# A change to a kernel

A Trainium2 kernel in Tile for eight cores. Each change is traced through the code before it is run; then its result is given, and at the end why.

## The inputs

From the reference program:

~~~python
D_MODEL = 2048
BATCH = 1
SEQ = 512
DEPTH = 1
N_META = 16
CHUNK = 64
N_HEADS_A = 8
HEAD_DIM_K = 128
HEAD_DIM_V = 128
QK_DIM = N_HEADS_A * HEAD_DIM_K
V_DIM = N_HEADS_A * HEAD_DIM_V
CONV_K = 4
POOL_WINDOWS = (2, 4, 8, 16)
N_POOL_GROUPS = 4
POOL_GROUP_DIM = 256
POOL_DIM = N_POOL_GROUPS * POOL_GROUP_DIM
FFN_DIM = -(-(8 * D_MODEL) // (3 * 256)) * 256
RMS_EPS = 1e-6
L2_EPS = 1e-6
IN_SIZES = (QK_DIM, QK_DIM, V_DIM, V_DIM, N_HEADS_A, N_HEADS_A, POOL_DIM, D_MODEL, D_MODEL)
IN_DIM = QK_DIM * 2 + V_DIM * 2 + N_HEADS_A * 2 + POOL_DIM + D_MODEL * 2
kernel_name = 'hybrid_gated_deltanet_multiscale_pool_block'
_drawn_inputs = setup_float32
def setup_float32(seed: int = 0) -> dict:
    key = jax.random.key(0)
    ks = jax.random.split(key, 20)
    f32 = jnp.float32
    nrm = lambda k, shape, scale: jax.random.normal(k, shape, f32) * scale
    gain = lambda k, shape: 1.0 + 0.02 * jax.random.normal(k, shape, f32)
    dt_init = jnp.exp(jax.random.uniform(ks[5], (DEPTH, N_HEADS_A), f32, np.log(1e-3), np.log(1e-1)))
    return {
        'x': nrm(ks[0], (BATCH, SEQ, D_MODEL), 1.0),
        'meta_tokens': nrm(ks[1], (N_META, D_MODEL), 1.0),
        'norm_mix_w': gain(ks[2], (DEPTH, D_MODEL)),
        'w_in': nrm(ks[3], (DEPTH, D_MODEL, IN_DIM), D_MODEL ** -0.5),
        'conv_w': nrm(ks[4], (DEPTH, CONV_K, 2 * QK_DIM + V_DIM), CONV_K ** -0.5),
        'a_log': jnp.log(jax.random.uniform(ks[6], (DEPTH, N_HEADS_A), f32, 1.0, 16.0)),
        'dt_bias': dt_init + jnp.log(-jnp.expm1(-dt_init)),
        'o_norm_w': gain(ks[7], (DEPTH, HEAD_DIM_V)),
        'w_proj_a': nrm(ks[8], (DEPTH, V_DIM, D_MODEL), V_DIM ** -0.5),
        'pool_w': nrm(ks[9], (DEPTH, N_POOL_GROUPS, POOL_GROUP_DIM, POOL_GROUP_DIM), POOL_GROUP_DIM ** -0.5),
        'pool_scale': gain(ks[10], (DEPTH, POOL_DIM)),
        'w_proj_b': nrm(ks[11], (DEPTH, POOL_DIM, D_MODEL), POOL_DIM ** -0.5),
        'w_out': nrm(ks[12], (DEPTH, D_MODEL, D_MODEL), D_MODEL ** -0.5),
        'norm_ffn_w': gain(ks[13], (DEPTH, D_MODEL)),
        'w_ffn_gate': nrm(ks[14], (DEPTH, D_MODEL, FFN_DIM), D_MODEL ** -0.5),
        'w_ffn_up': nrm(ks[15], (DEPTH, D_MODEL, FFN_DIM), D_MODEL ** -0.5),
        'w_ffn_down': nrm(ks[16], (DEPTH, FFN_DIM, D_MODEL), FFN_DIM ** -0.5),
        'norm_final_w': gain(ks[17], (D_MODEL,)),
    }
def setup_float32(seed=0):
    import zlib
    import numpy as np
    out = dict(_drawn_inputs(seed))
    spreads = {}
    factors = {'norm_mix_w': 3.821,
     'o_norm_w': 27.66,
     'pool_scale': 22.708,
     'norm_ffn_w': 14.935,
     'norm_final_w': 7.997}
    for name, (base, spread) in spreads.items():
        noise = np.random.default_rng([zlib.crc32(name.encode()), seed]).standard_normal(out[name].shape)
        drawn = base * np.exp(spread * noise) if base else spread * noise
        out[name] = __import__('jax').numpy.asarray(drawn.astype(out[name].dtype))
    for name, factor in factors.items():
        out[name] = (out[name] * factor).astype(out[name].dtype)
    return out
def setup_inputs():
    return {k: jnp.asarray(v).astype(jnp.bfloat16) for k, v in setup_float32(0).items()}
~~~

## The kernel

This version passes the check below. Parts that the changes do not touch are left out, as marked.

~~~python
import numpy as np
import ml_dtypes
import concourse.bass as bass
from concourse import mybir
BF = mybir.dt.bfloat16
F32 = mybir.dt.float32
OP = mybir.AluOpType
AF = mybir.ActivationFunctionType
ET = mybir.EngineType
GROUPS = [list(range(8))]
C3 = ("core_a", "core_b", "hbm")
def input_shard_spec():
# ... lines 13 to 27 left out
def _consts():
# ... lines 29 to 33 left out
    for l in range(7):
        b = 1 << l
        masks.append(((i // (2 * b) == j // (2 * b)) & ((i // b) % 2 == 1) & ((j // b) % 2 == 0)).astype(np.float32))
# ... lines 37 to 39 left out
    cb = np.stack([ident, np.ones((128, 128), np.float32)] + masks + [mt, ms], axis=1).astype(bf)
    cf = np.stack([up, mt, ms, ident, np.ones((128, 128), np.float32)], axis=1).astype(np.float32)
# ... lines 42 to 44 left out
    for g in range(4):
        win = 2 << g
        pw[g, :, 0] = ((s <= t) & (t - s < win)) / win - (s == t)
        pw[g, :, 1] = ((t + 128 - s) < win) / win
        sm = np.arange(16)[:, None]
        pw[g, :16, 2] = ((t + 16 - sm) < win) / win
    return cb, cf, pw.astype(bf)
def _spec():
    t = {}
    def a(name, shape, dt, b, d):
        t[name] = (shape, dt, b, d)
    a("cb", [11, 128], BF, 0, 9)
    a("cf", [5, 128], F32, 0, 8)
    a("epst", [4], F32, 0, 9)
    a("xm", [2048], BF, 0, 3)
    a("sq", [2048], BF, 0, 0)
    a("ss", [4], F32, 0, 0)
# ... lines 62 to 85 stand in the diff
    a("onw", [1], BF, 1, 5)
    a("adt", [2], BF, 0, 3)
    a("nfw", [2], BF, 1, 7)
    a("nff", [2], F32, 1, 7)
# ... lines 90 to 96 left out
    a("w_dt", [4, 256], BF, 7, 9)
    for n in "kqv":
        a("pre" + n, [531], BF, 0, 4)
    a("kT", [528], BF, 2, 5)
# ... lines 101 to 108 stand in the diff
    for n in ("af",):
        a(n, [2], F32, 1, 3)
    a("nega", [1], F32, 1, 3)
    for n in ("t1", "t2", "gg", "beta", "gc", "gl", "eg", "ekd", "egl", "beg", "nke", "r2", "br2", "rr"):
# ... lines 113 to 127 left out
    a("vb", [4, 128], BF, 3, 5)
    a("vbm", [128], BF, 3, 5)
# ... lines 130 to 134 left out
    for l in range(2):
        for g in range(2):
            a(f"RT{g}{l}", [2, 2, 128], BF, 4, 5)
            a(f"X{g}{l}", [2, 128], BF, 4, 4)
        a(f"RTm{l}", [2, 1, 16], BF, 4, 5)
        a(f"Xm{l}", [1, 16], BF, 4, 4)
# ... lines 141 to 151 stand in the diff
        a(f"S32{c}", [128], F32, 5, 5)
        a(f"Sb{c}", [128], BF, 5, 5)
        a(f"vn{c}", [128], BF, 5, 5)
    a("nw", [4, 128], BF, 5, 5)
    for h in range(2):
        a(f"so{h}", [256], BF, 5, 5)
# ... lines 158 to 164 stand in the diff
            a(f"mg{h}{ct}", [256], BF, 6, 7)
            a(f"mall{h}{ct}", [8, 256], BF, 5, 7)
            a(f"hw{h}{ct}", [256], BF, 7, 8)
            a(f"hall{h}{ct}", [8, 256], BF, 6, 8)
# ... lines 169 to 206 left out
def kernel(tc, ins, outs):
# ... lines 208 to 210 left out
    cb_d = nc.inline_tensor(cb_np, name="cbconst")
    cf_d = nc.inline_tensor(cf_np, name="cfconst")
    pw_d = nc.inline_tensor(pw_np, name="pwconst")
    V, S, P, G, SY = nc.vector, nc.scalar, nc.tensor, nc.gpsimd, nc.sync
# ... lines 215 to 222 left out
    ):
        tiles = {}
        def T(name, parts=128):
            if name not in tiles:
                shape, dt, b, d = spec[name]
                tiles[name] = pool.tile([parts] + shape, dt, offset=offs_[name], name="t_" + name)
            return tiles[name]
        def ps(shape, tag, dt=F32):
            nb = {"a": 3, "b": 2, "c": 2, "d": 1}[tag]
            return psum.tile(shape, dt, tag=tag, bufs=nb, name="ps" + tag)
        def mm(o, l, r, st, sp):
            return P.matmul(o, lhsT=l, rhs=r, start=st, stop=sp)
        def after(inst, dep):
            tc.add_manual_dep(inst.ins, dep.ins.name, SYNC, reason="queue order")
            return inst
# ... lines 238 to 346 stand in the diff
        t1, t2, gg, beta = T("t1"), T("t2"), T("gg"), T("beta")
        V.tensor_scalar(t1[:], ab[:, :, 1], af[:, 1:2], None, op0=OP.add)
        S.activation(t2[:], t1[:], AF.Abs)
        S.activation(t2[:], t2[:], AF.Exp, scale=-1.0)
        S.activation(t2[:], t2[:], AF.Ln, bias=1.0)
        V.scalar_tensor_tensor(t1[:], t1[:], 0.0, t2[:], op0=OP.max, op1=OP.add)
        V.tensor_scalar(gg[:], t1[:], nega[:], -1.0, op0=OP.mult, op1=OP.mult)
        S.activation(beta[:], ab[:, :, 0], AF.Exp, scale=-1.0)
        gB = T("gB")
# ... lines 356 to 364 stand in the diff
                r = mm(p[:], w[:, kt], hnk(kt), kt == 0, kt == 15)
            return r
# ... lines 367 to 372 stand in the diff
        pgb = ps([128, 4, 128], "c")
        for c in range(4):
            mm(pgb[:, c], gB[:, c], cf[:, 0], True, True)
        gc, gl = T("gc"), T("gl")
# ... lines 377 to 380 left out
        S.copy(gbs[:], pgb[:])
        dT, dS, dSm = T("dT"), T("dS"), T("dSm", 16)
        V.scalar_tensor_tensor(dSm[:], pgc[0:16, 128:144], gc[0:16, 4:5], cb[0:16, 10, 0:16], op0=OP.subtract, op1=OP.add)
        for c in range(4):
            V.scalar_tensor_tensor(dS[:, c], pgb[:, c], gc[:, c:c + 1], cb[:, 10], op0=OP.subtract, op1=OP.add)
        G.tensor_tensor(dT[:], gbs[:], gc[:, 0:4].unsqueeze(2).to_broadcast([128, 4, 128]), op=OP.subtract)
        G.tensor_tensor(dT[:], dT[:], cb[:, 9:10].to_broadcast([128, 4, 128]), op=OP.add)
        DS, DT, DSm, egb = T("DS"), T("DT"), T("DSm", 16), T("egb")
# ... lines 389 to 395 stand in the diff
        S.activation(DSm[:], dSm[:], AF.Exp, scale=-1.0)
        S.activation(DS[:], dS[:], AF.Exp, scale=-1.0)
# ... lines 398 to 409 stand in the diff
        part(pq, w_q, 0)
        kT, qT, vt, vm = T("kT"), T("qT"), T("vt"), T("vm", 16)
        pc = ps([128, 512], "b")
        for j in range(4):
            mm(pc[:], dg[:, 4 + j], pre["k"][:, 16 + j:528 + j], j == 0, j == 3)
        for j in range(4):
            mm(pmeta[:, 3], dg[:, 4 + j], pre["k"][:, j:16 + j], j == 0, j == 3)
        S.activation(kT[:, 0:16], pmeta[:, 3], AF.Silu)
        S.activation(kT[:, 16:528], pc[:], AF.Silu)
        for i in range(2):
            S.activation(tg[:, i], tg[:, i], AF.Tanh, scale=0.5)
        sk, sqq = T("sk"), T("sqq")
        V.tensor_tensor(sk[:], kT[:], kT[:], op=OP.mult)
        part(pq, w_q, 1)
        part(pq, w_q, 2)
        q_last = part(pq, w_q, 3)
# ... lines 426 to 428 left out
        after(SY.dma_start(out=poolw[:], in_=ins["pool_w"][0, 0].rearrange("(k p) n -> p k n", p=128)), q_last)
        SY.dma_start(out=pscale[:], in_=ins["pool_scale"][0].rearrange("(p o) -> p o", o=1))
        SY.dma_start(out=onw[:], in_=ins["o_norm_w"][0].rearrange("(p o) -> p o", o=1))
        SY.dma_start(out=nfw[:], in_=ins["norm_ffn_w"][0].rearrange("(k p) -> p k", p=128))
        SY.dma_start(out=wfin[:], in_=ins["norm_final_w"][:].partition_broadcast(128))
        w_a, w_b, w_o = T("w_a"), T("w_b"), T("w_o")
        SY.dma_start(out=w_b[:], in_=ins["w_proj_b"][0].rearrange("(k p) n -> p k n", p=128))
# ... lines 436 to 444 stand in the diff
        for c in range(4):
            mm(pgr[:, c], kx[c], kx[c], True, True)
        pgrm = ps([128, 512], "c")
        mm(pgrm[0:16, 0:16], kT[:, 0:16], kT[:, 0:16], True, True)
        for c in range(4):
            mm(pgrm[:, 16 + c:17 + c], sk[:, 16 + 128 * c:144 + 128 * c], ones[:, 0:1], True, True)
        mm(pgrm[0:16, 20:21], sk[:, 0:16], ones[:, 0:1], True, True)
        nke, r2, br2, rr = T("nke"), T("r2"), T("br2"), T("rr")
        G.memset(nke[:, 4:5], 1.0)
        V.tensor_scalar(nke[:, 0:4], pgrm[:, 16:20], 1e-6, None, op0=OP.add)
# ... lines 455 to 460 stand in the diff
        def offmask(l, eng):
            t = T(f"off{l % 4}")
            eng.tensor_tensor(t[:], A[:], cb[:, 2 + l:3 + l, :].to_broadcast([128, 4, 128]), op=OP.mult)
            return t
        def offmask_m(l):
            t = T(f"offm{l}", 16)
            G.tensor_tensor(t[:], Am[:].unsqueeze(1), cb[0:16, 2 + l:3 + l, 0:16], op=OP.mult)
            return t
# ... lines 469 to 490 stand in the diff
                    queue.pop(0)()
        def add(f, *a):
# ... lines 493 to 499 stand in the diff
                hold["cq"] = ps([128, 512], "a")
            mm(hold["cq"][:], dg[:, j], pre["q"][:, 16 + j:528 + j], j == 0, j == 3)
            if j == 3:
                S.activation(qT[:], hold["cq"][:], AF.Silu)
                V.scalar_tensor_tensor(sqq[:], qT[:], 16384e-6, qT[:], op0=OP.mult, op1=OP.mult)
                G.tensor_tensor(qd[:], qT[:], egb[:], op=OP.mult)
        def unit_v(kt):
            if kt == 0:
                hold["v"] = ps([128, 512], "a")
# ... lines 509 to 515 stand in the diff
                hold["cv"] = ps([128, 4, 128], "a")
            for j in range(4):
# ... lines 518 to 556 stand in the diff
            pzb = ps([128, 512], "a")
            for k in range(2):
                mm(pzb[:], poolw[:, k], pair[:, k], k == 0, k == 1)
            V.tensor_scalar(zb[:], pzb[:], psf[:], None, op0=OP.mult)
            cc.remote_dma_broadcast_einops(zball[:], zb[:], remote_sem=cc.sems[1], repeat="R p f -> S p R f")
            cc.wait_inc(cc.sems[1], 16, acquire=[zball[:]])
        def unit_z(kt):
            if kt == 0:
                hold["z"] = ps([128, 512], "a")
# ... lines 566 to 582 stand in the diff
            if r == 0:
                ybp[ct] = ps([128, 512], "a")
            mm(ybp[ct][:], w_b[:, r, 128 * ct:128 * ct + 128], zball[:, r], r == 0, r == 7)
        for kt in range(16):
            add(unit_v, kt)
            if kt == 4:
                add(evac_q)
        for j in range(4):
            add(conv_q, j)
        for kt in range(16):
# ... lines 593 to 610 stand in the diff
        def ibc(n, p):
            return cb[0:p, 0:1, 0:p].to_broadcast([p, n, p])
        def xstep(l, o, RT, n, p, tag, nm):
            px = ps([p, n, p], tag)
            for c in range(n):
                mm(px[:, c], o[c], cb[0:p, 0, 0:p] if l == 0 else RT[:, 0, c], True, True)
            X = T(f"X{nm}{l % 2}", p) if l else None
            if l:
                if p == 16:
                    V.tensor_copy(X[:], px[:])
                else:
                    S.copy(X[:], px[:])
            return px, X
        def rstep(l, o, RT, px, X, n, p, tag, nm, last):
# ... lines 625 to 631 left out
            for c in range(n):
                mm(pr[:, 0, c], RT[:, 1, c], X[:, c], True, True)
                if not last:
                    mm(pr[:, 1, c], X[:, c], RT[:, 1, c], True, True)
            V.tensor_tensor(new[:, 0:m], RT[:, 0:m], pr[:], op=OP.subtract)
            return new
        RT = [None, None]
        RTm = None
# ... lines 640 to 653 stand in the diff
                fill(2)
            if l >= 3:
                xm_ = xstep(l - 3, [offm[l - 3][:, 0]], RTm, 1, 16, "d", "m")
            for g in range(2):
                RT[g] = rstep(l, off[l][:, 2 * g:2 * g + 2], RT[g], xs[g][0], xs[g][1], 2, 128, "c", str(g), l == 6)
                fill(2)
            if l >= 3:
                RTm = rstep(l - 3, offm[l - 3][:], RTm, xm_[0], xm_[1], 1, 16, "d", "m", l == 6)
            if l + 3 < 7:
                off[l + 3] = offmask(l + 3, G)
            if l == 0:
                V.tensor_scalar(kdm[:], ptr[0:16, 4], ekd[0:16, 4:5], None, op0=OP.mult)
                V.tensor_tensor(kbg[:], ptr[:, 0:4], beg[:, 0:4].unsqueeze(2).to_broadcast([128, 4, 128]), op=OP.mult)
                V.tensor_tensor(kd[:], ptr[:, 0:4], ekd[:, 0:4].unsqueeze(2).to_broadcast([128, 4, 128]), op=OP.mult)
            if l == 4:
                ppt = ps([128, 4, 128], "b")
# ... lines 670 to 682 stand in the diff
            mm(pnw[:, c], kbg[:, c], Rf(c), True, True)
        pvm = ps([128, 512], "d")
        mm(pvm[0:16, 0:128], RTm[:, 0, 0], vbm[:], True, True)
        vnm = T("vnm", 16)
        V.tensor_copy(vnm[:], pvm[0:16, 0:128])
        V.tensor_scalar(nw[:], pnw[:], -1.0, None, op0=OP.mult)
        pS1 = ps([128, 128], "d")
        mm(pS1[:], kdm[:], vnm[:], True, True)
# ... lines 691 to 697 stand in the diff
            for cl in range(2):
                c = 2 * hf + cl
                pvn = ps([128, 128], "c")
                mm(pvn[:], Rf(c), vb[:, c], True, False)
# ... lines 702 to 705 left out
                fill(2)
                if c < 3:
# ... lines 708 to 710 left out
                    V.scalar_tensor_tensor(Sbn[:], S32[:], egl[:, c:c + 1], pSn[:], op0=OP.mult, op1=OP.add)
                    V.scalar_tensor_tensor(S32n[:], S32[:], egl[:, c:c + 1], pSn[:], op0=OP.mult, op1=OP.add)
                    Sb, S32 = Sbn, S32n
                mm(po[:, cl], vn[:], PT[:, c], False, True)
                fill(2)
            so, oz, lo, of = T(f"so{hf}"), T(f"oz{hf}"), T(f"lo{hf}"), T(f"of{hf}")
            pof = po[:].rearrange("p a b -> p (a b)")
            tk = slice(256 * hf, 256 * hf + 256)
            S.activation(so[:], pof, AF.Square)
            V.tensor_tensor(oz[:], pof, zw[:, tk], op=OP.mult)
            fill(3)
# ... lines 722 to 724 left out
            S.activation(lo[:], pso[:], AF.Ln, scale=1.0 / 128, bias=eq)
            S.activation(lo[:], lo[:], AF.Exp, scale=-0.5)
            V.tensor_tensor(of[:], oz[:], lo[:], op=OP.mult)
            cc.remote_dma_broadcast_einops(oall[hf][:], of[:], remote_sem=cc.sems[2 + hf], repeat="R p f -> S p R f")
# ... lines 729 to 735 stand in the diff
            S.activation(tg[:, i], tg[:, i], AF.Tanh, scale=0.5)
        for ct in range(2):
            for h in range(2):
                tk = slice(256 * h, 256 * h + 256)
                V.scalar_tensor_tensor(m2[h][:, ct], tg[:, 2 + ct, tk], 1.0, ybp[ct][:, tk], op0=OP.add, op1=OP.mult)
        xT = T("xT")
        ptx = ps([128, 2, 512], "b", BF)
        for r in range(8):
            for ct in range(2):
                P.transpose(ptx[:, ct, 64 * r:64 * r + 64], xg[:, r, 128 * ct:128 * ct + 128], cb[0:64, 0, 0:64])
# ... lines 746 to 751 left out
        cc3 = tc.collective(replica_groups=GROUPS, shared_outs=[t[:] for h in range(2) for t in mall[h]], sems=4,
                            stream="mrg")
        cc = cc3.__enter__()
        for hf in range(2):
            tk = slice(256 * hf, 256 * hf + 256)
            m1 = T(f"m1{hf}")
            for ct in range(2):
                mg = T(f"mg{hf}{ct}")
                pya = ps([128, 256], "a")
                for r in range(8):
                    mm(pya[:], w_a[:, r, 128 * ct:128 * ct + 128], oall[hf][:, r], r == 0, r == 7)
                V.scalar_tensor_tensor(m1[:, ct], tg[:, ct, tk], 1.0, pya[:], op0=OP.add, op1=OP.mult)
                V.tensor_tensor(mg[:], m1[:, ct], m2[hf][:, ct], op=OP.add)
                cc.remote_dma_broadcast_einops(mall[hf][ct][:], mg[:], remote_sem=cc.sems[2 * hf + ct],
                                               repeat="R p f -> S p R f")
        for hf in range(2):
            for ct in range(2):
                cc.wait_inc(cc.sems[2 * hf + ct], 16, acquire=[mall[hf][ct][:]])
        cc3.__exit__(None, None, None)
        gsrc = ins["w_ffn_gate"][0].rearrange("(k p) n -> p k n", p=128)
        usrc = ins["w_ffn_up"][0].rearrange("(k p) n -> p k n", p=128)
        w_gu = [T(f"w_gu{j}") for j in range(4)]
        chain = []
        def paced(inst, lag=2):
            if len(chain) >= lag:
                after(inst, chain[-lag])
            chain.append(inst)
        for j in range(4):
            k4 = slice(4 * j, 4 * j + 4)
            paced(SY.dma_start(out=w_gu[j][:, :, 0:704], in_=gsrc[:, k4]))
            paced(SY.dma_start(out=w_gu[j][:, :, 704:768], in_=usrc[:, k4, 640:704]))
            paced(SY.dma_start(out=w_gu[j][:, :, 768:1408], in_=usrc[:, k4, 0:640]))
        w_d, w_dt = T("w_d"), T("w_dt")
        h2b = [T(f"h2b{h}") for h in range(2)]
        cc4 = tc.collective(
            replica_groups=GROUPS,
            shared_outs=[t[:] for h in range(2) for t in hall[h]] + [t[:] for t in st]
            + [t[:] for h in range(2) for t in act[h]] + [t[:] for t in tail], sems=18, stream="ffn")
        cc = cc4.__enter__()
        def sumsq(hf):
            hs = T(f"hs{hf}")
            pst = ps([128, 2], "d")
            for t in range(2):
                for ct in range(2):
                    mm(pst[:, t:t + 1], hs[:, ct, 128 * t:128 * t + 128], cb[:, 1, 0:1], ct == 0, ct == 1)
            sst = T(f"sst{hf}")
            V.tensor_copy(sst[:], pst[:])
            cc.remote_dma_broadcast_einops(st[hf][:], sst[:], remote_sem=cc.sems[4 + hf], repeat="R p f -> S p R f")
            G.tensor_copy(h2b[hf][:], T(f"h2{hf}")[:])
        for hf in range(2):
            tk = slice(256 * hf, 256 * hf + 256)
            h2, hs = T(f"h2{hf}"), T(f"hs{hf}")
            for ct in range(2):
# ... lines 805 to 809 left out
                V.scalar_tensor_tensor(h2[:, ct], pw[:], 0.5, xT[:, ct, tk], op0=OP.mult, op1=OP.add)
                V.tensor_scalar(hw[:], h2[:, ct], nff[:, ct:ct + 1], None, op0=OP.mult)
                cc.remote_dma_broadcast_einops(hall[hf][ct][:], hw[:], remote_sem=cc.sems[2 * hf + ct],
                                               repeat="R p f -> S p R f")
                S.activation(hs[:, ct], h2[:, ct], AF.Square)
# ... lines 815 to 817 left out
        S.preload_act_table_set("natural_log_exp_and_others")
        for hf in range(2):
            for ct in range(2):
                cc.wait_inc(cc.sems[2 * hf + ct], 16, acquire=[hall[hf][ct][:]])
            cc.wait_inc(cc.sems[4 + hf], 16, acquire=[st[hf][:]])
        rbc = [T(f"rbc{h}") for h in range(2)]
        t2t = [T(f"tt{h}") for h in range(2)]
        def rstd(hf):
            rs, dgr = T(f"rs{hf}"), T(f"dgr{hf}")
            V.tensor_reduce(rs[:], st[hf][:].rearrange("p r t -> p t r"), axis=mybir.AxisListType.X, op=OP.add)
            S.activation(rs[:], rs[:], AF.Ln, scale=1.0 / 2048, bias=e6)
            S.activation(rs[:], rs[:], AF.Exp, scale=-0.5)
            for t in range(2):
                V.tensor_scalar(dgr[:, t], cf[:, 3], rs[:, t:t + 1], None, op0=OP.mult)
        def rstd2(hf):
            dgr = T(f"dgr{hf}")
            prb = ps([128, 2, 128], "d")
            for t in range(2):
                mm(prb[:, t], cf[:, 4], dgr[:, t], True, True)
            V.tensor_copy(rbc[hf][:], prb[:].rearrange("p a b -> p (a b)"))
        def wdload(dep):
            dsrc = ins["w_ffn_down"][0]
            for r in range(8):
                i = SY.dma_start(out=w_d[:, r], in_=dsrc[r * 704:r * 704 + 640, :].rearrange("(i p) n -> p i n", p=128))
                if r == 0:
                    after(i, dep)
            dtl = dsrc.rearrange("(r x) n -> x r n", x=704)
            SY.dma_start(out=w_dt[0:64], in_=dtl[640:704, 0::2, :])
            SY.dma_start(out=w_dt[64:128], in_=dtl[640:704, 1::2, :])
        korder = [2 * r + c for c in range(2) for r in range(8)]
        def gu(dst, hf, c0):
            for n, k in enumerate(korder):
                i = mm(dst, w_gu[k // 4][:, k % 4, c0:c0 + 128], hall[hf][k % 2][:, k // 2], n == 0, n == 15)
# ... lines 851 to 857 left out
        for hf in range(2):
            ptl = ps([128, 256], "a")
            tl_last = gu(ptl[:], hf, 640)
            if hf == 0:
# ... lines 862 to 864 left out
                S.preload_act_table_set("silu_and_others")
            gs, sg, us, ac = temps()
            V.tensor_tensor(gs[0:64], ptl[0:64], rbc[hf][0:64], op=OP.mult)
            S.activation(sg[0:64], gs[0:64], AF.Silu)
# ... lines 869 to 871 left out
            cc.remote_dma_broadcast_einops(tail[hf][:], ac[0:64, :], remote_sem=cc.sems[s0], repeat="R p f -> S p R f")
            for i in range(5):
# ... lines 874 to 878 left out
                if i == 2:
                    cc.wait_inc(cc.sems[s0], 16, acquire=[tail[hf][:]])
# ... lines 881 to 884 left out
                S.activation(sg[:], gs[:], AF.Silu)
                V.tensor_tensor(us[:], pg[:, 1], rbc[hf][:], op=OP.mult)
                V.tensor_tensor(ac[:], us[:], sg[:], op=OP.mult)
                cc.remote_dma_broadcast_einops(act[hf][i][:], ac[:], remote_sem=cc.sems[s0 + 1 + i],
                                               repeat="R p f -> S p R f")
        for hf in range(2):
            s0 = 6 + 6 * hf
            for i in range(5):
                cc.wait_inc(cc.sems[s0 + 1 + i], 16, acquire=[act[hf][i][:]])
        cc4.__exit__(None, None, None)
        S.preload_act_table_set("natural_log_exp_and_others")
        fal = [T(f"fal{i}") for i in range(4)]
        cc5 = tc.collective(replica_groups=GROUPS, shared_outs=[t[:] for t in fal], sems=4, stream="fin")
        cc = cc5.__enter__()
        def final(n):
            rf = T(f"rf{n}")
            V.tensor_reduce(rf[:], fal[n][:, :, 256:258].bitcast(F32).rearrange("p r t -> p t r"),
                            axis=mybir.AxisListType.X, op=OP.add)
            S.activation(rf[:], rf[:], AF.Ln, scale=1.0 / 2048, bias=e6)
            S.activation(rf[:], rf[:], AF.Exp, scale=-0.5)
            ot = T(f"ot{n % 2}")
            V.tensor_scalar(ot[:], fal[n][:, :, 0:256], rf[:], None, op0=OP.mult)
            SY.dma_start(out=out[0, 128 * n:128 * n + 128, :], in_=ot[:].rearrange("p r c -> p (r c)"))
        for hf in range(2):
            for t in range(2):
                tt = slice(128 * t, 128 * t + 128)
# ... lines 911 to 920 left out
                S.activation(fj[:], pd[:], AF.Square, accum_out=fs[:, 256:258].bitcast(F32))
                V.tensor_tensor(fs[:, 0:256], pd[:], wfin[:], op=OP.mult)
                cc.remote_dma_broadcast_einops(fal[n][:].bitcast(F32), fs[:].bitcast(F32), remote_sem=cc.sems[n],
                                               repeat="R p f -> S p R f")
                cc.wait_inc(cc.sems[n], 16, acquire=[fal[n][:]])
# ... lines 926 to 928 left out
        cc5.__exit__(None, None, None)
~~~

## The check

Each version is built for the chip and then run in the instruction-level simulator with its race detector on. The run must end, and the outputs must be finite and agree with the reference within bounds. A version can fail by a data race, a semaphore race, a deadlock, NaN or inf, wrong values, a read of memory that it has not written, or a refusal by the build. The simulator fills memory that was never written with NaN and refuses most reads of bytes that still belong to an earlier tile. Tile gives a tile its slot at its first write; tiles of one tag take their slots in the order in which the code first writes them, while other ready work may be reordered; a deadlock over slots is found when the kernel is built.

## Change 1, to the kernel above

~~~diff
--- before.py
+++ after.py
@@ -62,24 +62,29 @@
     a("wn", [16], BF, 0, 0)
     a("warm", [512], BF, 0, 1)
     a("wnr", [128], BF, 0, 0)
-    a("w_ab", [16, 16], BF, 0, 1)
-    a("diag", [80], BF, 0, 0)
+    a("of32", [128], F32, 0, 1)
+    a("diagf", [64], F32, 0, 1)
+    a("rsb", [64], F32, 0, 1)
+    a("rbx", [8, 64], F32, 0, 5)
+    a("rt", [4], F32, 0, 3)
+    a("zr", [512], BF, 4, 4)
+    a("diag", [16], BF, 0, 0)
     a("hm", [16, 16], BF, 0, 4)
     for j in range(4):
         a(f"hx{j}", [4, 64], BF, 0, 1)
         a(f"hn{j}", [8, 4, 64], BF, 0, 5)
-        a(f"hc{j}", [4, 8, 64], BF, 1, 4)
+        a(f"hc{j}", [4, 8, 64], BF, 1, 2)
     a("xg", [8, 256], BF, 0, 4)
     a("w_k", [16, 128], BF, 0, 2)
     a("w_q", [16, 128], BF, 0, 2)
     a("w_v", [16, 128], BF, 0, 4)
-    a("w_vp", [16, 128], BF, 0, 4)
+    a("w_vp", [16, 144], BF, 0, 2)
     a("cw", [3, 4], BF, 0, 4)
     a("dg", [12, 128], BF, 1, 4)
     a("w_z", [16, 128], BF, 1, 4)
     a("w_g0", [16, 256], BF, 0, 1)
     a("w_g1", [16, 256], BF, 2, 5)
-    a("pwc", [3, 128], BF, 0, 4)
+    a("pwc", [3, 128], BF, 0, 3)
     a("poolw", [2, 128], BF, 1, 5)
     a("pscale", [1], BF, 1, 5)
     a("psf", [1], F32, 1, 5)
@@ -101,8 +106,8 @@
     a("qT", [512], BF, 2, 5)
     a("vt", [4, 128], BF, 2, 5)
     a("vm", [128], BF, 2, 5)
-    a("pS", [4, 128], BF, 2, 5)
-    a("pm", [128], BF, 2, 5)
+    a("pS", [4, 128], BF, 1, 3)
+    a("pm", [128], BF, 1, 3)
     a("ab", [5, 2], F32, 0, 3)
     a("sk", [528], BF, 2, 3)
     a("sqq", [512], BF, 2, 5)
@@ -141,11 +146,11 @@
     a("zs", [512], BF, 3, 4)
     a("zw", [512], BF, 3, 5)
     a("tg", [4, 512], BF, 1, 6)
-    a("pooled", [512], BF, 4, 5)
-    a("pall", [8, 512], BF, 4, 5)
+    a("pooled", [512], BF, 2, 4)
+    a("pall", [8, 512], BF, 2, 4)
     a("pair", [2, 512], BF, 4, 5)
     a("zb", [512], BF, 4, 5)
-    a("zball", [8, 512], BF, 4, 6)
+    a("zball", [8, 512], BF, 2, 6)
     a("xT", [2, 512], BF, 4, 7)
     a("vnm", [128], BF, 5, 5)
     for c in range(5):
@@ -158,7 +163,7 @@
         a(f"oz{h}", [256], F32, 5, 5)
         a(f"lo{h}", [256], F32, 5, 5)
         a(f"of{h}", [256], BF, 5, 6)
-        a(f"oall{h}", [8, 256], BF, 4, 6)
+        a(f"oall{h}", [8, 256], BF, 2, 6)
         a(f"m1{h}", [2, 256], F32, 6, 6)
         a(f"m2{h}", [2, 256], F32, 5, 6)
         for ct in range(2):
@@ -238,109 +243,132 @@
         xm = T("xm", 80)
         cb, cf, wn = T("cb"), T("cf"), T("wn")
         ident, ones = cb[:, 0, :], cb[:, 1, :]
-        sq, ss, diag, hm, xg = T("sq", 80), T("ss", 80), T("diag", 80), T("hm"), T("xg", 64)
+        sq, ss, hm, xg = T("sq", 80), T("ss", 80), T("hm"), T("xg", 64)
+        diag, diagf, rsb, rbx, of32 = T("diag", 80), T("diagf", 64), T("rsb"), T("rbx"), T("of32", 64)
         hx = [T(f"hx{j}") for j in range(4)]
         hn = [T(f"hn{j}") for j in range(4)]
         SY.dma_start(out=xm[0:64], in_=ins["x"][0])
-        SY.dma_start(out=xm[64:80], in_=ins["meta_tokens"][:, :])
+        cc1 = tc.collective(replica_groups=GROUPS, shared_outs=[t[:] for t in hn] + [xg[:], rbx[:]], sems=6, stream="hn")
+        cc = cc1.__enter__()
+        wnr = T("wnr", 16)
+        S.dma_start(out=cb[:, 0:2], in_=cb_d[:, 0:2, :])
+        S.dma_start(out=wnr[:], in_=ins["norm_mix_w"][0].rearrange("(k p) -> k p", p=128))
         S.preload_act_table_set("natural_log_exp_and_others")
         warm = T("warm")
         V.memset(warm[:], 0.0)
-        cc1 = tc.collective(replica_groups=GROUPS, shared_outs=[t[:] for t in hn] + [xg[:]], sems=5, stream="hn")
-        cc = cc1.__enter__()
         def warmup(n):
             pwm = ps([128, 512], "b")
             for _ in range(n):
                 mm(pwm[:], warm[:, 0:128], warm[:], True, True)
-        warmup(6)
-        wnr = T("wnr", 16)
-        S.dma_start(out=cb[:, 0:2], in_=cb_d[:, 0:2, :])
-        S.dma_start(out=wnr[:], in_=ins["norm_mix_w"][0].rearrange("(k p) -> k p", p=128))
+        pid = SY.partition_id()
+        vpid = V.partition_id()
         win = ins["w_in"][0].rearrange("(k p) n -> p k n", p=128)
-        w_ab = T("w_ab")
-        S.dma_start(out=w_ab[:], in_=win[:, :, 4096:4112])
-        pid = SY.partition_id()
+        def wload(dst, col, n, ks=slice(0, 16)):
+            return SY.dma_start(out=dst, in_=win[:, ks, bass.ds(pid * n + col, n)])
+        w_g = [T("w_g0"), T("w_g1")]
+        wload(w_g[0][:, 0:8], 5136, 256, slice(0, 8))
+        SY.dma_start(out=xm[64:80], in_=ins["meta_tokens"][:, :])
+        epst = T("epst")
+        for i, v in enumerate([1e-6, 1.28e-10, 1.0]):
+            G.memset(epst[:, i:i + 1], v)
+        G.memset(of32[:], 1.0)
+        e6, eq, e1 = epst[:, 0:1], epst[:, 1:2], epst[:, 2:3]
         gpid = G.partition_id()
-        vpid = V.partition_id()
-        def wload(dst, col, n):
-            return SY.dma_start(out=dst, in_=win[:, :, bass.ds(pid * n + col, n)])
-        w_g = [T("w_g0"), T("w_g1")]
-        wload(w_g[0][:], 5136, 256)
-        cw = T("cw")
-        for s in range(3):
-            SY.dma_start(
-                out=cw[:, s], in_=ins["conv_w"][0][:, bass.ds(pid * 128 + s * 1024, 128)].rearrange("j c -> c j"))
-        epst = T("epst")
-        for i, v in enumerate([1e-6, 1.28e-10]):
-            G.memset(epst[:, i:i + 1], v)
-        e6, eq = epst[:, 0:1], epst[:, 1:2]
         pre = {}
         for nm in "kqv":
             pre[nm] = T("pre" + nm)
             G.memset(pre[nm][:, 0:3], 0.0)
         ab = T("ab")
         G.memset(ab[:], 0.0)
+        warmup(6)
         pwn = ps([128, 16], "d", BF)
         P.transpose(pwn[:], wnr[:], cb[0:16, 0, 0:16])
-        warmup(4)
-        S.activation(sq[:, 0:1100], xm[:, 0:1100], AF.Square, accum_out=ss[:, 0:1])
-        V.scalar_tensor_tensor(sq[:, 1100:2048], xm[:, 1100:2048], 1.0, xm[:, 1100:2048], op0=OP.mult, op1=OP.mult,
-                               accum_out=ss[:, 1:2])
         V.tensor_copy(wn[:], pwn[:])
-        V.tensor_tensor(ss[:, 2:3], ss[:, 0:1], ss[:, 1:2], op=OP.add)
-        S.activation(ss[:, 3:4], ss[:, 2:3], AF.Ln, scale=1.0 / 2048, bias=e6[0:80])
-        S.activation(ss[:, 3:4], ss[:, 3:4], AF.Exp, scale=-0.5)
-        V.tensor_scalar(diag[:], cb[0:80, 0, 0:80], ss[:, 3:4], None, op0=OP.mult)
+        S.activation(sq[0:64], xm[0:64], AF.Square, accum_out=ss[0:64, 0:1])
+        S.activation(ss[0:64, 1:2], ss[0:64, 0:1], AF.Ln, scale=1.0 / 2048, bias=e6[0:64])
+        S.activation(ss[0:64, 1:2], ss[0:64, 1:2], AF.Exp, scale=-0.5)
         hx_i = []
         for j in range(4):
-            pt = ps([128, 4, 80], "a")
+            pt = ps([128, 4, 64], "a", BF)
             for k in range(4):
-                mm(pt[:, k], xm[:, (4 * j + k) * 128:(4 * j + k + 1) * 128], diag[:], True, True)
+                P.transpose(pt[:, k], xm[0:64, (4 * j + k) * 128:(4 * j + k + 1) * 128], cb[0:64, 0, 0:64])
             wv = wn[:, 4 * j:4 * j + 4].unsqueeze(2)
-            hx_i.append(V.tensor_tensor(hx[j][:], pt[:, :, 0:64], wv.to_broadcast([128, 4, 64]), op=OP.mult))
-            V.tensor_tensor(hm[:, 4 * j:4 * j + 4], pt[:, :, 64:80], wv.to_broadcast([128, 4, 16]), op=OP.mult)
+            hx_i.append(V.tensor_tensor(hx[j][:], pt[:], wv.to_broadcast([128, 4, 64]), op=OP.mult))
             cc.remote_dma_broadcast_einops(
                 hn[j][:].rearrange("p r k t -> p r (k t)"), hx[j][:].rearrange("p k t -> p (k t)"),
                 remote_sem=cc.sems[j], repeat="R p f -> S p R f")
+        V.tensor_scalar(diagf[:], cb[0:64, 0, 0:64], ss[0:64, 1:2], None, op0=OP.mult)
+        prs = ps([128, 64], "c")
+        mm(prs[:], of32[:], diagf[:], True, True)
+        V.tensor_copy(rsb[:], prs[:])
+        cc.remote_dma_broadcast_einops(rbx[:], rsb[:], remote_sem=cc.sems[5], repeat="R p f -> S p R f")
         warmup(4)
         for j in range(4):
             cc.wait_inc(cc.sems[j], 16, acquire=[hn[j][:]])
+        cc.wait_inc(cc.sems[5], 16, acquire=[rbx[:]])
+        rb = rbx[:].rearrange("p r t -> p (r t)")
+        S.activation(sq[64:80], xm[64:80], AF.Square, accum_out=ss[64:80, 0:1])
+        S.activation(ss[64:80, 1:2], ss[64:80, 0:1], AF.Ln, scale=1.0 / 2048, bias=e6[64:80])
+        S.activation(ss[64:80, 1:2], ss[64:80, 1:2], AF.Exp, scale=-0.5)
+        V.tensor_scalar(diag[64:80], cb[64:80, 0, 64:80], ss[64:80, 1:2], None, op0=OP.mult)
         def hnk(kt):
             return hn[kt // 4][:, :, kt % 4, :]
         w_k, w_q, w_v, w_vp, w_z = T("w_k"), T("w_q"), T("w_v"), T("w_vp"), T("w_z")
-        adt, pwc = T("adt"), T("pwc")
-        after(SY.dma_start(out=cf[:, 0:1], in_=cf_d[:, 0:1, :]), hx_i[2])
+        adt, pwc, cw = T("adt"), T("pwc"), T("cw")
+        after(wload(w_g[0][:, 8:16], 5136, 256, slice(8, 16)), hx_i[1])
+        for s in range(3):
+            i = SY.dma_start(
+                out=cw[:, s], in_=ins["conv_w"][0][:, bass.ds(pid * 128 + s * 1024, 128)].rearrange("j c -> c j"))
+            if s == 0:
+                after(i, hx_i[3])
+        SY.dma_start(out=w_vp[:, :, 128:144], in_=win[:, :, 4096:4112])
+        wload(w_vp[:, :, 0:128], 4112, 128)
+        SY.dma_start(out=cf[:, 0:1], in_=cf_d[:, 0:1, :])
         SY.dma_start(out=adt[:, 0:1], in_=ins["a_log"][0:1, :].partition_broadcast(128).rearrange("p a b -> p (a b)"))
         SY.dma_start(out=adt[:, 1:2], in_=ins["dt_bias"][0:1, :].partition_broadcast(128).rearrange("p a b -> p (a b)"))
         wload(w_k[:], 1024, 128)
         SY.dma_start(out=cb[:, 2:11], in_=cb_d[:, 2:11, :])
+        SY.dma_start(out=pwc[:], in_=pw_d[bass.ds(pid // 2, 1)].rearrange("o p a b -> (o p) a b"))
         wload(w_q[:], 0, 128)
         wload(w_v[:], 2048, 128)
-        wload(w_vp[:], 4112, 128)
-        SY.dma_start(out=pwc[:], in_=pw_d[bass.ds(pid // 2, 1)].rearrange("o p a b -> (o p) a b"))
         hc = [T(f"hc{j}") for j in range(4)]
         tg = T("tg")
         dg = T("dg")
         def mkdg(s):
             for j in range(4):
                 V.tensor_scalar(dg[:, s * 4 + j], ident, cw[:, s, j:j + 1], None, op0=OP.mult)
-        pab = ps([128, 4, 5, 16], "b")
         pga = [ps([128, 512], "a"), ps([128, 512], "a")]
         for j in range(4):
+            for i in range(2):
+                for kt in range(4 * j, 4 * j + 4):
+                    mm(pga[i][:], w_g[0][:, kt, 128 * i:128 * i + 128], hnk(kt), kt == 0, kt == 15)
             V.tensor_copy(hc[j][:], hn[j][:].rearrange("p r k t -> p k r t"))
-            for kt in range(4 * j, 4 * j + 4):
-                mm(pga[0][:], w_g[0][:, kt, 0:128], hnk(kt), kt == 0, kt == 15)
-            for c in range(4):
-                for kt in range(4 * j, 4 * j + 4):
-                    stt = hc[kt // 4][:, kt % 4, 2 * c:2 * c + 2].rearrange("p r t -> p (r t)")
-                    mm(pab[:, j, c], stt, w_ab[:, kt], kt % 4 == 0, kt % 4 == 3)
-            for kt in range(4 * j, 4 * j + 4):
-                mm(pab[0:16, j, 4], hm[:, kt], w_ab[:, kt], kt % 4 == 0, kt % 4 == 3)
-            mkdg((1, 0, 2, 3)[j]) if j < 3 else None
-        V.tensor_reduce(ab[:, 0:4], pab[:, :, 0:4, bass.ds(vpid, 2, step=8)].rearrange("p j c t -> p c t j"),
-                        axis=mybir.AxisListType.X, op=OP.add)
-        V.tensor_reduce(ab[0:16, 4:5], pab[0:16, :, 4:5, bass.ds(vpid, 2, step=8)].rearrange("p j c t -> p c t j"),
-                        axis=mybir.AxisListType.X, op=OP.add)
+        pmt = ps([128, 16, 16], "d")
+        for kt in range(16):
+            mm(pmt[:, kt], xm[64:80, kt * 128:kt * 128 + 128], diag[64:80], True, True)
+        V.tensor_tensor(hm[:], pmt[:], wn[:].unsqueeze(2).to_broadcast([128, 16, 16]), op=OP.mult)
+        rt = T("rt")
+        prt = ps([128, 4], "c")
+        for c in range(4):
+            mm(prt[:, c:c + 1], rb[0:1, 128 * c:128 * c + 128], e1[0:1], True, True)
+        V.tensor_copy(rt[:], prt[:])
+        for i in range(2):
+            V.tensor_tensor(tg[:, i], pga[i][:], rb, op=OP.mult)
+        pS, pm = T("pS"), T("pm", 16)
+        pps = [ps([128, 2, 144], "b"), ps([128, 2, 144], "b")]
+        for c in range(4):
+            for kt in range(16):
+                stt = hc[kt // 4][:, kt % 4, 2 * c:2 * c + 2].rearrange("p r t -> p (r t)")
+                mm(pps[c // 2][:, c % 2], stt, w_vp[:, kt], kt == 0, kt == 15)
+            V.tensor_scalar(ab[:, c], pps[c // 2][:, c % 2, bass.ds(vpid + 128, 2, step=8)], rt[:, c:c + 1], None, op0=OP.mult)
+            V.tensor_scalar(pS[:, c], pps[c // 2][:, c % 2, 0:128], rt[:, c:c + 1], None, op0=OP.mult)
+        ppm = ps([16, 144], "d")
+        for kt in range(16):
+            mm(ppm[:], hm[:, kt], w_vp[:, kt], kt == 0, kt == 15)
+        V.tensor_copy(ab[0:16, 4], ppm[:, bass.ds(vpid + 128, 2, step=8)])
+        V.tensor_copy(pm[:], ppm[:, 0:128])
+        for s in (1, 0, 2):
+            mkdg(s)
         af, nega = T("af"), T("nega")
         V.tensor_copy(af[:], adt[:])
         S.activation(nega[:], af[:, 0:1], AF.Exp)
@@ -356,9 +384,6 @@
         V.tensor_copy(gB[:], gg[:].unsqueeze(2).to_broadcast([128, 5, 128]))
         V.tensor_scalar(beta[:], beta[:], 1.0, None, op0=OP.add)
         V.reciprocal(beta[:], beta[:])
-        for kt in range(16):
-            mm(pga[1][:], w_g[0][:, kt, 128:256], hnk(kt), kt == 0, kt == 15)
-        V.tensor_copy(tg[:, 0], pga[0][:])
         pmeta = ps([128, 5, 16], "d")
         def part(p, w, j):
             for kt in range(4 * j, 4 * j + 4):
@@ -367,6 +392,9 @@
         def meta(i, w):
             for kt in range(16):
                 mm(pmeta[:, i], w[:, kt], hm[:, kt], kt == 0, kt == 15)
+        pk = ps([128, 512], "a")
+        for j in range(2):
+            part(pk, w_k, j)
         pgc = ps([128, 512], "c")
         mm(pgc[:, 0:5], cf[:, 0], gg[:], True, True)
         mm(pgc[:, 128:144], gB[0:16, 4], cf[0:16, 0, 0:16], True, True)
@@ -389,7 +417,6 @@
         eg, ekd, egl, beg = T("eg"), T("ekd"), T("egl"), T("beg")
         V.tensor_tensor(ekd[:], gl[:], gc[:], op=OP.subtract)
         V.tensor_scalar(ekd[:], ekd[:], 0.0, None, op0=OP.min)
-        V.tensor_copy(tg[:, 1], pga[1][:])
         S.activation(egb[:], gbs[:].rearrange("p c t -> p (c t)"), AF.Exp)
         S.activation(eg[:], gc[:], AF.Exp)
         S.activation(egl[:], gl[:], AF.Exp)
@@ -398,12 +425,29 @@
         S.activation(ekd[:], ekd[:], AF.Exp)
         S.activation(DT[:], dT[:], AF.Exp)
         S.preload_act_table_set("silu_and_others")
-        pk = ps([128, 512], "a")
-        for j in range(4):
-            k_last = part(pk, w_k, j)
+        part(pk, w_k, 2)
+        ppo = ps([128, 512], "b")
+        for c in range(4):
+            mm(ppo[:, 128 * c:128 * c + 128], pS[:, c], pwc[:, 0], True, False)
+            if c == 0:
+                mm(ppo[:, 0:128], pm[:], pwc[0:16, 2], False, True)
+            else:
+                mm(ppo[:, 128 * c:128 * c + 128], pS[:, c - 1], pwc[:, 1], False, True)
+        k_last = part(pk, w_k, 3)
         meta(0, w_k)
-        V.tensor_copy(pre["k"][:, 19:531], pk[:])
+        V.tensor_tensor(pre["k"][:, 19:531], pk[:], rb, op=OP.mult)
         V.tensor_copy(pre["k"][:, 3:19], pmeta[:, 0])
+        pooled, pall, zball = T("pooled"), T("pall"), T("zball")
+        oall = [T("oall0"), T("oall1")]
+        V.tensor_copy(pooled[:], ppo[:])
+        cc.remote_dma_broadcast_einops(xg[:], xm[0:64, :], remote_sem=cc.sems[4], rearrange="R p (S c) -> S p R c")
+        cc.wait_inc(cc.sems[4], 16, acquire=[xg[:]])
+        cc1.__exit__(None, None, None)
+        cc2 = tc.collective(replica_groups=GROUPS, shared_outs=[pall[:], zball[:], oall[0][:], oall[1][:]],
+                            sems=4, stream="mid")
+        cc = cc2.__enter__()
+        cc.remote_dma_broadcast_einops(pall[:], pooled[:], remote_sem=cc.sems[0], repeat="R p f -> S p R f")
+        cc.wait_inc(cc.sems[0], 16, acquire=[pall[:]])
         after(wload(w_z[:], 3072, 128), k_last)
         wload(w_g[1][:], 5136 + 2048, 256)
         pq = ps([128, 512], "a")
@@ -436,9 +480,6 @@
         SY.dma_start(out=w_a[:], in_=ins["w_proj_a"][0].rearrange("(k p) n -> p k n", p=128))
         SY.dma_start(out=w_o[:], in_=ins["w_out"][0].rearrange("(k p) n -> p k n", p=128))
         SY.dma_start(out=cf[:, 3:5], in_=cf_d[:, 3:5, :])
-        cc.remote_dma_broadcast_einops(xg[:], xm[0:64, :], remote_sem=cc.sems[4], rearrange="R p (S c) -> S p R c")
-        cc.wait_inc(cc.sems[4], 16, acquire=[xg[:]])
-        cc1.__exit__(None, None, None)
         A, Am = T("A"), T("Am", 16)
         kx = [kT[:, 16 + 128 * c:144 + 128 * c] for c in range(4)]
         pgr = ps([128, 4, 128], "b")
@@ -455,6 +496,10 @@
         V.tensor_scalar(nke[0:16, 4:5], pgrm[0:16, 20:21], 1e-6, None, op0=OP.add)
         V.reciprocal(r2[:], nke[:])
         V.tensor_tensor(br2[:], r2[:], beta[:], op=OP.mult)
+        S.preload_act_table_set("natural_log_exp_and_others")
+        S.activation(rr[:], nke[:], AF.Ln)
+        S.activation(rr[:], rr[:], AF.Exp, scale=-0.5)
+        S.preload_act_table_set("silu_and_others")
         for c in range(4):
             V.scalar_tensor_tensor(A[:, c], pgr[:, c], br2[:, c:c + 1], DS[:, c], op0=OP.mult, op1=OP.mult)
         V.scalar_tensor_tensor(Am[:], pgrm[0:16, 0:16], br2[0:16, 4:5], DSm[:], op0=OP.mult, op1=OP.mult)
@@ -469,22 +514,19 @@
         off = [offmask(0, V), offmask(1, V), offmask(2, G)] + [None] * 4
         offm = [offmask_m(l) for l in range(4)]
         V.tensor_tensor(beg[:], br2[:], eg[:], op=OP.mult)
+        V.tensor_tensor(rr[:], rr[:], beta[:], op=OP.mult)
         ptr = ps([128, 5, 128], "a", BF)
         for c in range(4):
             P.transpose(ptr[:, c], kx[c], ident)
         P.transpose(ptr[0:16, 4], kT[:, 0:16], ident)
         kbg, kd, kdm, vb, vbm = T("kbg"), T("kd"), T("kdm", 16), T("vb"), T("vbm", 16)
-        zs, zw = T("zs"), T("zw")
-        pS, pm = T("pS"), T("pm", 16)
-        pooled, pall, zball = T("pooled"), T("pall"), T("zball")
+        zr, zs, zw = T("zr"), T("zs"), T("zw")
         pair, zb = T("pair"), T("zb")
-        oall = [T("oall0"), T("oall1")]
         PT, qd = T("PT"), T("qd")
         m2 = [T("m20"), T("m21")]
         queue = []
         table = ["silu"]
         raw = []
-        ccm = []
         def fill(n):
             for _ in range(n):
                 if queue:
@@ -493,7 +535,7 @@
             queue.append(lambda: f(*a))
         hold = {}
         def evac_q():
-            V.tensor_copy(pre["q"][:, 19:531], pq[:])
+            V.tensor_tensor(pre["q"][:, 19:531], pq[:], rb, op=OP.mult)
             V.tensor_copy(pre["q"][:, 3:19], pmeta[:, 1])
         def conv_q(j):
             if j == 0:
@@ -509,7 +551,7 @@
             mm(hold["v"][:], w_v[:, kt], hnk(kt), kt == 0, kt == 15)
             if kt == 15:
                 meta(2, w_v)
-                S.copy(pre["v"][:, 19:531], hold["v"][:])
+                V.tensor_tensor(pre["v"][:, 19:531], hold["v"][:], rb, op=OP.mult)
                 V.tensor_copy(pre["v"][:, 3:19], pmeta[:, 2])
         def conv_v(c):
             if c == 0:
@@ -518,39 +560,14 @@
                 mm(hold["cv"][:, c], pre["v"][:, 16 + 128 * c + j:144 + 128 * c + j], dg[:, 8 + j], j == 0, j == 3)
             if c == 3:
                 S.activation(vt[:], hold["cv"][:], AF.Silu)
-        def unit_p(c, q4):
-            if q4 == 0 and c == 0:
-                hold["p"] = ps([128, 4, 128], "a")
-            for kt in range(4 * q4, 4 * q4 + 4):
-                stt = hc[kt // 4][:, kt % 4, 2 * c:2 * c + 2].rearrange("p r t -> p (r t)")
-                mm(hold["p"][:, c], stt, w_vp[:, kt], kt == 0, kt == 15)
-            if q4 == 3 and c == 3:
-                S.copy(pS[:], hold["p"][:])
-        def unit_m(h):
-            if h == 0:
-                hold["m"] = ps([128, 512], "a")
-            for kt in range(8 * h, 8 * h + 8):
-                mm(hold["m"][0:16, 0:128], hm[:, kt], w_vp[:, kt], kt == 0, kt == 15)
-            if h == 1:
-                V.tensor_copy(pm[:], hold["m"][0:16, 0:128])
-        def unit_pool():
-            ppo = ps([128, 512], "a")
-            for c in range(4):
-                mm(ppo[:, 128 * c:128 * c + 128], pS[:, c], pwc[:, 0], True, False)
-                if c == 0:
-                    mm(ppo[:, 0:128], pm[:], pwc[0:16, 2], False, True)
-                else:
-                    mm(ppo[:, 128 * c:128 * c + 128], pS[:, c - 1], pwc[:, 1], False, True)
-            S.copy(pooled[:], ppo[:])
-            cc2 = tc.collective(replica_groups=GROUPS, shared_outs=[pall[:], zball[:], oall[0][:], oall[1][:]],
-                                sems=4, stream="mid")
-            ccm.append(cc2)
-            cc = cc2.__enter__()
-            ccm.append(cc)
-            cc.remote_dma_broadcast_einops(pall[:], pooled[:], remote_sem=cc.sems[0], repeat="R p f -> S p R f")
-            cc.wait_inc(cc.sems[0], 16, acquire=[pall[:]])
+                V.tensor_tensor(vb[:], vt[:], rr[:, 0:4].unsqueeze(2).to_broadcast([128, 4, 128]), op=OP.mult)
+        def unit_vm():
+            pvm = ps([128, 512], "a")
+            for j in range(4):
+                mm(pvm[0:16, 0:128], pre["v"][:, j:16 + j], dg[:, 8 + j], j == 0, j == 3)
+            S.activation(vm[:], pvm[0:16, 0:128], AF.Silu)
+            V.tensor_scalar(vbm[:], vm[:], rr[0:16, 4:5], None, op0=OP.mult)
         def unit_zb():
-            cc = ccm[1]
             G.tensor_copy(pair[:], pall[:, bass.ds((gpid // 2) * 2, 2), :])
             V.tensor_copy(psf[:], pscale[:])
             V.tensor_copy(nff[:], nfw[:])
@@ -566,17 +583,18 @@
             mm(hold["z"][:], w_z[:, kt], hnk(kt), kt == 0, kt == 15)
             if kt == 15:
                 assert table[0] == "silu"
-                S.activation(zs[:], hold["z"][:], AF.Silu)
+                V.tensor_tensor(zr[:], hold["z"][:], rb, op=OP.mult)
+                S.activation(zs[:], zr[:], AF.Silu)
                 V.tensor_scalar(zw[:], zs[:], onw[:], None, op0=OP.mult)
         def unit_g(i, kt):
             if kt == 0:
                 hold["g"] = ps([128, 512], "a")
             mm(hold["g"][:], w_g[1][:, kt, 128 * i:128 * i + 128], hnk(kt), kt == 0, kt == 15)
             if kt == 15:
+                V.tensor_tensor(tg[:, 2 + i], hold["g"][:], rb, op=OP.mult)
                 if table[0] == "silu":
-                    S.activation(tg[:, 2 + i], hold["g"][:], AF.Tanh, scale=0.5)
+                    S.activation(tg[:, 2 + i], tg[:, 2 + i], AF.Tanh, scale=0.5)
                 else:
-                    V.tensor_copy(tg[:, 2 + i], hold["g"][:])
                     raw.append(2 + i)
         ybp = {}
         def unit_y(ct, r):
@@ -593,18 +611,12 @@
             add(unit_z, kt)
             if kt % 4 == 3:
                 add(conv_v, kt // 4)
-        for c in range(4):
-            for q4 in range(4):
-                add(unit_p, c, q4)
-        add(unit_m, 0)
-        add(unit_m, 1)
+            if kt == 4:
+                add(unit_zb)
+        add(unit_vm)
         for i in range(2):
             for kt in range(16):
                 add(unit_g, i, kt)
-                if i == 0 and kt == 2:
-                    add(unit_pool)
-                if i == 1 and kt == 10:
-                    add(unit_zb)
         for ct in range(2):
             for r in range(8):
                 add(unit_y, ct, r)
@@ -640,14 +652,6 @@
         fill(8)
         for l in range(7):
             xs = []
-            if l == 5:
-                S.preload_act_table_set("natural_log_exp_and_others")
-                table[0] = "exp"
-                S.activation(rr[:], nke[:], AF.Ln)
-                S.activation(rr[:], rr[:], AF.Exp, scale=-0.5)
-                V.tensor_tensor(rr[:], rr[:], beta[:], op=OP.mult)
-                V.tensor_scalar(vbm[:], vm[:], rr[0:16, 4:5], None, op0=OP.mult)
-                V.tensor_tensor(vb[:], vt[:], rr[:, 0:4].unsqueeze(2).to_broadcast([128, 4, 128]), op=OP.mult)
             for g in range(2):
                 o = off[l][:, 2 * g:2 * g + 2]
                 xs.append(xstep(l, [o[:, 0], o[:, 1]], RT[g], 2, 128, "b", str(g)))
@@ -670,13 +674,9 @@
                 for c in range(4):
                     mm(ppt[:, c], kx[c], qT[:, 128 * c:128 * c + 128], True, True)
                 V.tensor_tensor(PT[:], ppt[:], DT[:], op=OP.mult)
-                while "cv" not in hold or "z" not in hold or len(queue) > 77:
-                    fill(1)
-                hold["m"] = ps([128, 512], "a")
-                for j in range(4):
-                    mm(hold["m"][0:16, 128:256], pre["v"][:, j:16 + j], dg[:, 8 + j], j == 0, j == 3)
-                S.activation(vm[:], hold["m"][0:16, 128:256], AF.Silu)
         Rf = lambda c: RT[c // 2][:, 0, c % 2]
+        S.preload_act_table_set("natural_log_exp_and_others")
+        table[0] = "exp"
         nw = T("nw")
         pnw = ps([128, 4, 128], "b")
         for c in range(4):
@@ -691,7 +691,6 @@
         S32, Sb = T("S320"), T("Sb0")
         V.tensor_copy(Sb[:], pS1[:])
         V.tensor_copy(S32[:], pS1[:])
-        cc = ccm[1]
         fill(3)
         for hf in range(2):
             po = ps([128, 2, 128], "b")
@@ -729,7 +728,7 @@
             fill(4)
         for hf in range(2):
             cc.wait_inc(cc.sems[2 + hf], 16, acquire=[oall[hf][:]])
-        ccm[0].__exit__(None, None, None)
+        cc2.__exit__(None, None, None)
         S.preload_act_table_set("silu_and_others")
         fill(1000)
         for i in raw:
~~~

### Trace

1. Hunks in order.
 - Spec: `w_ab` goes. `of32`, `diagf`, `rsb`, `rbx`, `rt`, `zr` arrive. `diag` becomes [16], `w_vp` becomes [16,144]. `hc`, `pwc`, `pS`, `pm` end earlier; `pooled`, `pall`, `zball`, `oall` start at phase 2.
 - Front: raw transposes replace the diagonal matmuls, and the rstd travels alone through `rbx` on `cc.sems[5]` (sems=6). Meta rows use partitions 64:80. The PSUM tags are a, b, c, d.
 - Gates: `pga` is scaled by `rb`. `pps` and `ppm` yield `ab`, `pS`, `pm`.
 - Mid: `pk` is split, the pool unit moves up into `ppo` ("b"), and `cc2` opens there.
 - `rr` is computed early. `vb` moves into `conv_v`, `vbm` into `unit_vm`. The queue is reordered, and the l==5 block and the l==4 while loop go. `ccm` becomes `cc2`/`cc`.

2. Transposes. `pt = ps([128, 4, 64], "a", BF)` is 512 bytes per partition. Each `P.transpose(pt[:, k], xm[0:64, ...], cb[0:64, 0, 0:64])` writes 64 two-byte elements at byte 128k. The Trainium skill says a two-byte transpose writes aligned pairs and clears bank bits without accumulating; 64 is even, the starts are 4-byte aligned, and nothing accumulates here. The multiply has one PSUM input and one SBUF input. Legal.

3. Is rstd applied exactly once to every product of `hn`? `hx` is now x·w. `rsb` is `of32`ᵀ(64×128) times `diagf`(64×64), so every partition holds rstd[t]. `rbx` is [8,64] fp32, matching "R p f -> S p R f". The users of `hn` are: gates i=0,1 (`pga[i]*rb`), k (`pk*rb`), q (`evac_q`), v (`unit_v`), z (`zr`), g1 (`tg[:, 2 + i]`), and `pps` through `hc` (scaled by `rt`). All are covered once. The meta columns are excluded, since `hm` takes rstd through `diag`. Closed.

4. Token-major scale. `mm(prt[:, c:c+1], rb[0:1, 128*c:...], e1[0:1], True, True)` has K=1, M=128, N=1, both operands fp32. `e1` is `epst[:, 2:3]`; the loop over `[1e-6, 1.28e-10, 1.0]` writes column 2, inside the [4] tile. The result is rstd of token 128c+p on partition p. The `stt` columns are ranks 2c and 2c+1, 64 tokens each, the same order.

5. Meta rows. `diag` is [80,16]; `diag[64:80]` is written from `cb[64:80, 0, 64:80]`, the diagonal block, times `ss[64:80, 1:2]`. `xm[64:80]` and `diag[64:80]` both start at partition 64, one legal row tile. All 16 writes to `pmt` come from that row tile; the earlier user of bank "d", `pwn`, is read by `V.tensor_copy(wn[:], pwn[:])` before its slot is freed. The vector inputs all start in one quadrant. Rows 0:64 of `diag` are unwritten, and nothing reads them.

6. `ab` indices. `w_vp[:, :, 128:144]` holds columns 4096..4111 and `[0:128]` the pool slice at 4112+128·pid. `bass.ds(vpid + 128, 2, step=8)` takes 128+vpid and 136+vpid; the last, at vpid 7, is 143 of 144. Column 0 is still the beta group and column 1 the decay group. `ab[:, c]` is [128,2], matching. Row group 4 beyond partition 16 keeps the memset zero.

7. PSUM groups. `pps` is [128,2,144] fp32 = 1152 bytes, one bank. Group c=0 ends at kt=15 before c=1 opens with start, so clearing the bits loses no partial sum. `ppo` opens and closes each c in turn: c=0 start then `pm` stop, c=3 start then `pS[:, 2]` stop. `pga[0]` and `pga[1]` interleave, but in separate banks.

8. Slots. Tag "a": `pt` four times, `pga` twice, `pk`, `pq`, `ptr`, then the queue. `pk` needs a `pt` slot, already read; `pq` needs a `pga` slot, freed by the `tg` multiply. Tag "b": two warmups, `pps` twice, `ppo`, `pc`. `ppo` needs the first `pps`, whose V reads precede it. Tag "c": `prs`, `prt`, `pgc`, `pgb`. Tag "d": `pwn`, `pmt`, `ppm`, `pmeta`, each read before the next. No cycle.

9. Are `vb` and `vbm` written before the solve reads them, now that the while loop is gone? Queue: 16 `unit_v` + `evac_q` = 17; 4 `conv_q` = 21; 16 `unit_z` + 4 `conv_v` + `unit_zb` = 42; `unit_vm` = 43; g1 44..75; y 76..91. Pops: `fill(8)`, then four `fill(2)` per l, two in each g loop. After l=0: 16. After l=3: 40. During l=4: 43 is passed. After l=6: 64. So `vb` (pop 42) and `vbm` (pop 43) are written well before `mm(pvm[0:16, 0:128], RTm[:, 0, 0], vbm[:], ...)`. `qT` (pop 21) falls in l=1, ahead of `ppt` at l=4.

10. Queue slots in "a". `pq`, `ptr`, v fill three. cq (pop 18) needs `pq`, freed by `evac_q` at pop 6. z (pop 22) falls in l=1, after the `ptr` reads emitted at l=0. cv (pop 26) needs v, read at pop 17. `pzb` (pop 28) needs cq, read at pop 21. `unit_vm` needs one of zb, z, cv, all read by then. `pmeta` has its last read at pop 17 (l=1), and tag "d" is next asked for at l=3.

11. Activation tables. `rr` uses Ln and Exp between the two preloads, and `qT`, `zs`, `vt`, `vm` follow the silu preload. `table[0] = "exp"` is set after 64 pops, so the assert in `unit_z` (pop 41 or earlier) holds, and g1 i=0 (pop 59) takes Tanh. i=1 finishes at pop 75, goes to `raw` already scaled by `rb`, and receives Tanh later. `rr` is multiplied by `beta` before `conv_v` uses it; `beta` comes from the reciprocal far above.

12. Collectives. `cc1` has sems 0..5; `cc.sems[5]` has one broadcast and one 16-wait acquiring `rbx`, while xg keeps sems[4]. `cc1.__exit__` precedes `cc2.__enter__`. `cc2` uses 0 (pall), 1 (zball), 2 and 3 (oall). Does the closure `cc` in `unit_zb` name `cc2`? It is popped at 28 or earlier, and `cc` is next rebound at `cc3`. Yes.

13. Lifetimes. `hc` (1,2) is last read by `pps`; `pS`, `pm`, `pwc` by `ppo`; `pall` (2,4) by `unit_zb` in l=2 or so; `rbx` (0,5) by pop 75. After 64: `fill(3)` 67, then the first hf pass has two chunks of `fill(2)` twice, 75, still in phase 5. `wn`, `ss`, `diag` end at phase 0, yet `hm` and `pmt` use them after the first `hc` write. Could that lock? Neither `pmt` nor `hm` depends on `hc`, so a shared address would only delay `hc`. The allocator lines are left out.

14. Space. Phases 2 and 3 gain about 25 KiB (1+8+8+8); `hc` returns 16 KiB from phase 3. The full sum cannot be formed because much of the spec is left out. Printed phase-2 tiles come to well below 208 KiB.

15. DMA waits. `after(wload(w_g[0][:, 8:16] ...), hx_i[1])` waits on V work that needs only `xm`, `wnr`, `cb`, issued earlier. The `w_z` load waits on `k_last`, whose inputs (`w_k`, and `pwc` for `ppo`) are issued ahead of it. No cycle.

16. Weighing. No fault is found. The riskiest accesses are the reads of `vbm` and `vb` after the while loop is gone, closed by 64 pops against 43 needed. What remains open is the placement of phase-0 tiles that outlive the first `hc` write. The forecast is a pass.

Verdict before the run: it passes the check (chance of passing: 77 in 100).

### Result

The version deadlocked.

~~~text
concourse.bass_interp.DeadlockException: Deadlock detected!
Tile t_hc0_238 (needed by I-254, InstTensorCopy from kernel.py::345) is waiting for a slot of tag 'offset=29184 bytes=4096 bufs=1 align_bytes=32' of pool 'sb' (bufs=1); live tiles on the bytes of that tag's free slots: t_wn_105.
If tiles on the same bytes must be live at the same time, give one of them other bytes, for example with offset= or a larger ring window.
Core 0, ins I-263, InstTensorCopy from kernel.py::345 deadlocked waiting for instruction I-254, InstTensorCopy from kernel.py::345 to start in instruction I-263
Core 0, ins I-272, InstTensorCopy from kernel.py::345 deadlocked waiting for instruction I-263, InstTensorCopy from kernel.py::345 to start in instruction I-272
Core 0, ins I-299, InstTensorTensor from kernel.py::349 deadlocked waiting for instruction I-281, InstTensorCopy from kernel.py::345 to start in instruction I-299
Core 0, ins I-306, InstTensorCopy from kernel.py::354 deadlocked waiting for instruction I-299, InstTensorTensor from kernel.py::349 to start in instruction I-306
Core 0, ins I-307, InstTensorTensor from kernel.py::356 deadlocked waiting for instruction I-306, InstTensorCopy from kernel.py::354 to start in instruction I-307
Core 0, ins I-308, InstTensorTensor from kernel.py::356 deadlocked waiting for instruction I-307, InstTensorTensor from kernel.py::356 to start in instruction I-308
Core 0, ins I-313, InstMatmult from kernel.py::239 deadlocked waiting for instruction I-254, InstTensorCopy from kernel.py::345 to complete in instruction I-313
Core 0, ins I-314, InstMatmult from kernel.py::239 deadlocked waiting for instruction I-254, InstTensorCopy from kernel.py::345 to complete in instruction I-314
Core 0, ins I-314, InstMatmult from kernel.py::239 deadlocked waiting for instruction I-313
~~~

## Why change 1 failed

Another version passed the same check. Against the failing version:

~~~diff
--- before.py
+++ after.py
@@ -57,9 +57,9 @@
     a("cf", [5, 128], F32, 0, 8)
     a("epst", [4], F32, 0, 9)
     a("xm", [2048], BF, 0, 3)
-    a("sq", [2048], BF, 0, 0)
-    a("ss", [4], F32, 0, 0)
-    a("wn", [16], BF, 0, 0)
+    a("sq", [2048], BF, 0, 1)
+    a("ss", [4], F32, 0, 1)
+    a("wn", [16], BF, 0, 1)
     a("warm", [512], BF, 0, 1)
     a("wnr", [128], BF, 0, 0)
     a("of32", [128], F32, 0, 1)
@@ -68,7 +68,7 @@
     a("rbx", [8, 64], F32, 0, 5)
     a("rt", [4], F32, 0, 3)
     a("zr", [512], BF, 4, 4)
-    a("diag", [16], BF, 0, 0)
+    a("diag", [16], BF, 0, 1)
     a("hm", [16, 16], BF, 0, 4)
     for j in range(4):
         a(f"hx{j}", [4, 64], BF, 0, 1)
~~~

The spec still declares `a("wn", [16], BF, 0, 0)`, ended after phase 0, while `hc` starts in phase 1, so placement may give both the same bytes. The message shows it did: `t_hc0_238` waits for its slot at offset 29184, and the live tile on those bytes is `t_wn_105`.

The change moved a read of `wn` past that point. Before, `hm` was written inside the `hx` loop, ahead of every `hc` copy. Now `V.tensor_tensor(hm[:], pmt[:], wn[:].unsqueeze(2)...)` follows the loop holding `V.tensor_copy(hc[j][:], ...)`.

The cycle: I-254, the first `hc` copy, needs `wn` released; the release needs the last read of `wn`, I-299. I-299 waits for I-281, an `hc` copy, to start. The message prints I-263 behind I-254 and I-272 behind I-263; the link from I-281 to I-272 is not printed but follows the same loop order. The matmuls I-313 and I-314 wait on I-254 as victims.

The deciding rule, from the message and the check's slot rule: a tile's first write waits for release of the bytes, and, as the message prints for this build, each of these Vector instructions waits for one emitted before it to start.

In the first hunk, `a("wn", [16], BF, 0, 1)` makes the phases overlap, so the bytes separate: a cure. The `sq` and `ss` edits there are not shown to be needed.

On a chip. The build stops while the instructions are being ordered, so no program exists and nothing reaches a chip.

The trace in hindsight. Step 13 went wrong. It noted that "`hm` and `pmt` use them after the first `hc` write", asked "Could that lock?", and closed with "Neither `pmt` nor `hm` depends on `hc`, so a shared address would only delay `hc`." It tested data dependence alone. Both the `hc` copies and the `hm` multiply are `V` instructions, the multiply is emitted after them, and the message prints the multiply, I-299, waiting for an `hc` copy, I-281, to start, so it cannot start first, while the copy needs its read finished. The printed pair `wn` 0,0 and `hc` 1,2, plus that order on `V`, showed the danger; the actual shared offset came only from the message.

For `diag` the delay argument does hold: its last reader, the `pmt` matmul on `P`, is emitted ahead of the first matmul that reads `hc`, and nothing it needs comes from an `hc` copy. Step 13 was also wrong to list `ss`: neither `hm` nor `pmt` reads it, and its last read, the `V.tensor_scalar` that writes `diag[64:80]`, is emitted before the first `hc` copy.

Step 14's "well below 208 KiB" was given without its sum and covers only the printed tiles, so it left the full budget open; no fault came from it. Step 16 then ranked `vb` and `vbm` as riskiest, above the place that failed.

To carry over. When a change moves a tile's last read later, compare that read with the tile's declared last phase. If a tile of the next phase is first written earlier on the same engine, shared bytes can make a cycle, even with no data dependence between the two instructions.
